# A change to a kernel

A Trainium2 kernel in Tile. Each change is traced through the code before it is run; then its result is given, and at the end why.

## The inputs

From the reference program:

~~~python
D_MODEL = 1024
BATCH = 1
SEQ = 1024
DEPTH = 1
GRID_W = 64
N_META = 16
EPS = 1e-6
NA_HEADS = 8
NA_HEAD_DIM = 64
NA_WIDTH = NA_HEADS * NA_HEAD_DIM
NA_WIN_H = 8
NA_WIN_W = 16
HG_HEADS = 4
HG_DK = 128
HG_DV = 128
HG_KDIM = HG_HEADS * HG_DK
HG_VDIM = HG_HEADS * HG_DV
HG_CHUNK = 16
D_FF = 4 * D_MODEL
IN_SPLIT = (NA_WIDTH, NA_WIDTH, NA_WIDTH,
            HG_KDIM, HG_KDIM, HG_KDIM, HG_VDIM, HG_VDIM,
            D_MODEL, D_MODEL)
IN_COLS = sum(IN_SPLIT)
kernel_name = "hybrid_natten_hgrn2_griffin_block"
_drawn_inputs = setup_inputs
def setup_inputs(seed: int = 0) -> dict:
    key = jax.random.key(seed)
    ks = jax.random.split(key, 14)
    f32 = jnp.float32
    nrm = lambda k, shape, s: jax.random.normal(k, shape, f32) * s
    return {
        "x": nrm(ks[0], (BATCH, SEQ, D_MODEL), 1.0),
        "meta_tokens": nrm(ks[1], (N_META, D_MODEL), 1.0),
        "w_in": nrm(ks[2], (DEPTH, D_MODEL, IN_COLS), D_MODEL ** -0.5),
        "w_na_out": nrm(ks[3], (DEPTH, NA_WIDTH, D_MODEL), NA_WIDTH ** -0.5),
        "w_hg_out": nrm(ks[4], (DEPTH, HG_VDIM, D_MODEL), HG_VDIM ** -0.5),
        "w_o": nrm(ks[5], (DEPTH, D_MODEL, D_MODEL), D_MODEL ** -0.5),
        "w_up": nrm(ks[6], (DEPTH, D_MODEL, D_FF), D_MODEL ** -0.5),
        "w_down": nrm(ks[7], (DEPTH, D_FF, D_MODEL), D_FF ** -0.5),
        "norm_mix": 1.0 + nrm(ks[8], (DEPTH, D_MODEL), 0.05),
        "norm_mlp": 1.0 + nrm(ks[9], (DEPTH, D_MODEL), 0.05),
        "norm_final": 1.0 + nrm(ks[10], (D_MODEL,), 0.05),
        "hg_norm": 1.0 + nrm(ks[11], (DEPTH, HG_VDIM), 0.05),
        "na_rpb": nrm(ks[12], (DEPTH, NA_HEADS, 2 * NA_WIN_H - 1, 2 * NA_WIN_W - 1), 0.1),
        "hg_lb_logits": nrm(ks[13], (2, DEPTH + 1, HG_KDIM), 0.5),
    }
def setup_inputs(seed=0):
    import zlib
    import numpy as np
    out = dict(_drawn_inputs(seed))
    spreads = {}
    factors = {'hg_norm': 3.246, 'na_rpb': 8.0, 'hg_lb_logits': 3.418}
    for name, (base, spread) in spreads.items():
        noise = np.random.default_rng([zlib.crc32(name.encode()), seed]).standard_normal(out[name].shape)
        drawn = base * np.exp(spread * noise) if base else spread * noise
        out[name] = __import__('jax').numpy.asarray(drawn.astype(out[name].dtype))
    for name, factor in factors.items():
        out[name] = (out[name] * factor).astype(out[name].dtype)
    return out
~~~

## The kernel

This version passes the check below. Parts that the changes do not touch are left out, as marked.

~~~python
from contextlib import ExitStack
import numpy as np
import concourse.bass as bass
import concourse.tile as tile
from concourse import mybir
from concourse.masks import make_identity
from concourse._compat import with_exitstack
F32 = mybir.dt.float32
F32R = mybir.dt.float32r
I32 = mybir.dt.int32
AF = mybir.ActivationFunctionType
ALU = mybir.AluOpType
AX = mybir.AxisListType
AP = bass.AP
PSUM = bass.MemoryType.PSUM
P = 128
D = 1024
KC = D // P
T = 1024
TH = 512
NM = 16
ROWS = 16
NSTRIP = 8
NPAIR = 4
NHG = 4
DFF = 4096
EPS = 1e-6
BIG = 1e30
C_QN, C_KN, C_VN, C_Q, C_ZF, C_ZB, C_I, C_G, C_GN, C_GH = (
    0, 512, 1024, 1536, 2048, 2560, 3072, 3584, 4096, 5120)
# ... lines 31 to 37 stand in the diff
    a = t[:, 0:1]
# ... lines 39 to 45 stand in the diff
    up_s, wps = ExitStack(), ExitStack()
    up = up_s.enter_context(tc.tile_pool(name="up", bufs=1))
    padp = ctx.enter_context(tc.tile_pool(name="padp", bufs=1, side="right"))
    padp.tile([P, 56], F32, name="pad")
    wp = wps.enter_context(tc.tile_pool(name="wp", bufs=2))
    banks = {"mm": ctx.enter_context(tc.tile_pool(name="ps_mm", bufs=2, space=PSUM))}
    ps_stack = ExitStack()
    mm_cycle = []
    def psum_pools(**bufs):
        ps_stack.close()
        mm_cycle[:] = ["mm"] * 2 + ["mx"] * bufs.get("mx", 0)
        for tag, n in bufs.items():
            banks[tag] = ps_stack.enter_context(
                tc.tile_pool(name=f"ps_{tag}", bufs=n, space=PSUM, reuse_waits="tile"))
    def bank(tag, name):
        return banks[tag].tile([P, 4, P], F32, tag=tag, name=name)
    ctx.callback(ps_stack.close)
    psum_pools(mx=1, a=3, b=2)
    ident = cp.tile([P, P], F32, name="ident")
    make_identity(nc, ident)
    half_c = cp.tile([P, 8], F32, name="half")
    pool.memset(half_c, -0.5)
    gain_sb = cp.tile([P, NHG], F32, name="gain_sb")
    lb_sb = cp.tile([P, 2, NHG], F32, name="lb_sb")
    oml_sb = cp.tile([P, 2, NHG], F32, name="oml_sb")
    def mm_tile(n=512, name="mm"):
        mm_cycle.append(mm_cycle.pop(0))
        return bank(mm_cycle[-1], name).rearrange("p a b -> p (a b)")[:, :n]
    def rsqrt_mean(dst, ssq, n, tmp):
        pool.tensor_scalar(tmp, ssq, 1.0 / n, EPS, op0=ALU.mult, op1=ALU.add)
        pool.tensor_tensor(dst, tmp, half_c[:tmp.shape[0], :tmp.shape[1]], op=ALU.pow)
    def split(hi, lo, src):
        act.copy(hi, src)
        dve.tensor_tensor(lo, src, hi.bitcast(F32), op=ALU.subtract)
    def norm_transpose(sp_pool, src, g_bc, dst, c0, n, nbuf):
        ssq = sp_pool.tile([P, 1], F32, tag="ssq", name="ssq", bufs=4)
        rs = sp_pool.tile([P, 1], F32, tag="rs", name="rs", bufs=4)
        tm = sp_pool.tile([P, 1], F32, tag="rtm", name="rtm", bufs=4)
        a = sp_pool.tile([P, D], F32, tag="na", name="na", bufs=nbuf)
        act.activation(a[:n], src, AF.Square, accum_out=ssq[:n])
        rsqrt_mean(rs[:n], ssq[:n], D, tm[:n])
        dve.scalar_tensor_tensor(a[:n], src, rs[:n], g_bc[:n], op0=ALU.mult, op1=ALU.mult)
        for j in range(2):
            pt = bank("a", "pt")
            for k in range(4):
                pe.transpose(pt[:, k, :n], a[:n, (4 * j + k) * P:(4 * j + k + 1) * P], ident[:n, :n])
            hi = dst[0][:, 4 * j:4 * j + 4, c0:c0 + n]
            lo = dst[1][:, 4 * j:4 * j + 4, c0:c0 + n]
            act.copy(hi, pt[:, :, :n])
            dve.tensor_tensor(lo, pt[:, :, :n], hi.bitcast(F32), op=ALU.subtract)
    def load_block(src, kc, scale=None, eng=dve):
        raw = wp.tile([P, KC, P], F32, tag="raw", name="raw")
        hi = wp.tile([P, KC, P], F32R, tag="hi", name="hi")
        lo = wp.tile([P, KC, P], F32R, tag="lo", name="lo")
        sp.dma_start(raw[:, :kc], src.rearrange("(k p) c -> p k c", p=P))
        if scale is None:
            act.copy(hi[:, :kc], raw[:, :kc])
            eng.tensor_tensor(lo[:, :kc], raw[:, :kc], hi[:, :kc].bitcast(F32), op=ALU.subtract)
        else:
            act.mul(hi[:, :kc], raw[:, :kc], scale)
            dve.scalar_tensor_tensor(
                lo[:, :kc].rearrange("p k c -> p (k c)"), raw[:, :kc].rearrange("p k c -> p (k c)"), scale,
                hi[:, :kc].rearrange("p k c -> p (k c)").bitcast(F32), op0=ALU.mult, op1=ALU.subtract)
        return hi, lo
    def mm3(ps, lh, ll, rh, rl, first, last):
        pe.matmul(ps, lh, rh, start=first, stop=False)
        pe.matmul(ps, lh, rl, start=False, stop=False)
        pe.matmul(ps, ll, rh, start=False, stop=last)
# ... lines 114 to 117 left out
    with tc.tile_pool(name="p0", bufs=1) as p0:
        g_bc = p0.tile([P, D], F32, name="g_bc")
        xm = p0.tile([NM, D], F32, name="xm")
        xt = [p0.tile([P, D], F32, tag="xt", name="xt", bufs=8) for _ in range(8)]
        def load_x(i):
            sp.dma_start(xt[i], x[i * P:(i + 1) * P, :])
        load_x(0)
        sp.dma_start(xm, meta)
        sp.dma_start(g_bc, g_mix.rearrange("(o d) -> o d", o=1).broadcast_to([P, D]))
# ... lines 127 to 132 left out
        sp.dma_start(gain_sb, gain)
        norm_transpose(p0, xm, g_bc, aT[0], TH, NM, 3)
        norm_transpose(p0, xt[0], g_bc, aT[0], 0, P, 3)
        for i in range(1, 8):
            norm_transpose(p0, xt[i], g_bc, aT[i // 4], (i % 4) * P, P, 3)
        lt = p0.tile([P, 2, 2, NHG], F32, name="lt")
        sp.dma_start(lt.rearrange("p a b c -> p (a b c)"), lbl)
        mx = p0.tile([P, 2, NHG], F32, name="mx")
        dve.tensor_tensor(mx, lt[:, :, 0], lt[:, :, 1], op=ALU.max)
        pool.tensor_tensor(lt[:, :, 0], lt[:, :, 0], mx, op=ALU.subtract)
        pool.tensor_tensor(lt[:, :, 1], lt[:, :, 1], mx, op=ALU.subtract)
        act.activation(lt.rearrange("p a b c -> p (a b c)"), lt.rearrange("p a b c -> p (a b c)"), AF.Exp)
        pool.tensor_tensor(mx, lt[:, :, 0], lt[:, :, 1], op=ALU.add)
        dve.reciprocal(mx, mx)
        pool.tensor_tensor(lb_sb, lt[:, :, 0], mx, op=ALU.mult)
        pool.tensor_tensor(oml_sb, lt[:, :, 1], mx, op=ALU.mult)
# ... lines 149 to 152 left out
    for hd in range(NHG):
        if hd == 0:
            order += [C_ZF, C_ZB, C_Q]
        order.append(C_I + hd * P)
        if hd + 1 < NHG:
            order += [C_ZF + (hd + 1) * P, C_ZB + (hd + 1) * P]
        order.append(C_G + hd * P)
        if hd + 1 < NHG:
            order.append(C_Q + (hd + 1) * P)
# ... lines 162 to 165 left out
    def proj_steps(col, evac, meta_evac=None):
        hi, lo = block_of(col)
        if col in order[:-1]:
            nxt = order[order.index(col) + 1]
            if nxt not in early:
                early[nxt] = block_of(nxt)
        if meta_evac is not None:
            pieces = [(0, 0, 256, 0, 0), (0, 256, 256 + NM, 256, NM)]
        else:
            pieces = [(0, 0, TH, 0, 0)]
        pieces.append((1, 0, TH, TH, 0))
        for h, c0, n, t0, nm in pieces:
            ps = mm_tile(n)
            for k in range(KC):
                mm3(ps, hi[:, k], lo[:, k], aT[h][0][:, k, c0:c0 + n], aT[h][1][:, k, c0:c0 + n],
# ... lines 181 to 183 left out
            evac(ps[:, :n - nm], t0, n - nm)
# ... lines 185 to 189 left out
    def block_sums(k, tiles):
# ... lines 191 to 195 left out
        def minus(v, r, a, b):
            pool.tensor_tensor(r, a, b, op=ALU.subtract)
# ... lines 198 to 205 left out
    def gates_of(hd, hp, tiles):
# ... lines 207 to 209 left out
        fm = hp.tile([P, NM], F32, tag="fm", name="fm", bufs=2)
        km = hp.tile([P, NM], F32, tag="km", name="km", bufs=2)
        tiles += T0, X0, Y, fm, km
        def gate(d):
            lb = lb_sb[:, d, hd:hd + 1]
            oml = oml_sb[:, d, hd:hd + 1]
            def ev(ps, t0, n):
                sf, sn = (hp.tile([P, TH], F32, tag="gt", name=q, bufs=4) for q in ("sf", "sn"))
                act.activation(sf[:, :n], ps, AF.Sigmoid)
                act.activation(sn[:, :n], ps, AF.Sigmoid, scale=-1.0)
                dve.tensor_scalar(T0[:, 1 - d, t0:t0 + n], sf[:, :n], oml, lb, op0=ALU.mult, op1=ALU.add)
                for par in range(2):
                    dst = X0 if par == d else Y
                    dve.tensor_scalar(fap(dst, t0 + par, [[2, n // 2]]), fap(sn, par, [[2, n // 2]]), oml, None,
                                      op0=ALU.mult)
            def mev(ps):
                act.activation(fm, ps, AF.Sigmoid)
                act.activation(km, ps, AF.Sigmoid, scale=-1.0)
                dve.tensor_scalar(fm, fm, oml, lb, op0=ALU.mult, op1=ALU.add)
                dve.tensor_scalar(km, km, oml, None, op0=ALU.mult)
# ... lines 230 to 238 left out
    def hgrn(hd, hp, lmask_get, gates, more):
# ... lines 240 to 244 left out
        for lv in range(NLEV):
            TN = hp.tile([P, 2, n // 2], F32, tag=f"T{lv + 1}", name="TN")
            dve.tensor_tensor(TN.rearrange("p a b -> p (a b)"), fap(TL[-1], 0, [[2, n]]), fap(TL[-1], 1, [[2, n]]),
                               op=ALU.mult)
            TL.append(TN)
# ... lines 250 to 254 left out
        def ev_q(ps, t0, n):
            h = t0 // TH
            act.activation(qs[h], ps, AF.Sigmoid)
            dve.tensor_tensor(qs[h], qs[h], ps, op=ALU.mult)
            q2 = fap(qs[h], 0, [[0, 2], [1, TH]])
            dve.tensor_tensor(QQ[:, :, t0:t0 + TH], T0[:, :, t0:t0 + TH], q2, op=ALU.mult)
        proj(C_Q + hd * P, ev_q)
        V = hp.tile([P, 8, P], F32, tag="V", name="V")
        Vm = hp.tile([NM, P], F32, tag="Vm", name="Vm")
        def ev_v(ps, t0, n):
            vt = tmp("vt")
            dve.tensor_copy(vt[:, :n], ps)
            pt = bank("b", "vpt")
            for j in range(n // P):
                pe.transpose(pt[:, j], vt[:, j * P:(j + 1) * P], ident)
            dve.tensor_copy(V[:, t0 // P:(t0 + n) // P], pt[:, :n // P])
        def mev_v(ps):
            vt = hp.tile([P, NM], F32, tag="vtm", name="vtm")
            act.copy(vt, ps)
            pt = bank("b", "vmpt")
            pe.transpose(pt[:NM, 0], vt, ident)
            act.copy(Vm, pt[:NM, 0])
        gs = hp.tile([P, T], F32, tag="gs", name="gs")
        def ev_g(ps, t0, n):
            act.activation(gs[:, t0:t0 + n], ps, AF.Sigmoid)
            dve.tensor_tensor(gs[:, t0:t0 + n], gs[:, t0:t0 + n], ps, op=ALU.mult)
# ... lines 281 to 283 left out
        else:
            last_g.append((C_G + hd * P, ev_g))
# ... lines 286 to 293 left out
        def score_bank():
            return bank("a", "sc").rearrange("p a b -> p (a b)")
        sc = score_bank()[:, :8 * KG].rearrange("p (g q) -> p g q", q=KG)
        for hf in range(2):
# ... lines 298 to 300 left out
            for c in range(4):
                for i in range(0, P, KG):
                    t = slice(c * P + i, c * P + i + KG)
                    pe.matmul(sc[i:i + KG, 4 * hf + c], kd[:, t], qs[hf][:, t], start=True, stop=True,
                              tile_position=(0, i))
        act.copy(AW, sc)
        X, h, n = X0, 1, T
        for lv in range(NLEV):
# ... lines 309 to 311 left out
            sc = score_bank()[:, :8 * w].rearrange("p (g q) -> p g q", q=w)
            for g in range(8):
                for i in range(0, P, m):
                    t0 = g * P + i
                    if h < KG:
                        q = fap(QQ, t0, [[2 * h, KG // (2 * h)], [T + h, 2], [1, h]])
                    else:
                        q = QQ[:, 0, t0 - h:t0] if i // h % 2 else QQ[:, 1, t0 + h:t0 + 2 * h]
                    pe.matmul(sc[i:i + m, g], X[:, t0:t0 + m], q, start=True, stop=True, tile_position=(0, i))
            between()
            Xn = hp.tile([P, T], F32, tag="X", name="X", bufs=3)
            if lv < NLEV - 1:
# ... lines 324 to 326 left out
                dve.tensor_tensor(fap(Xn, 0, ends), fap(X, 0, ends),
                                   fap(TT, n + 1, [[4, g], [1 - n, 2], [0, h]]), op=ALU.mult)
                pool.tensor_tensor(fap(Y, h, mid3), fap(X, h, mid3),
                                   fap(TT, 0, [[4, g], [n + 3, 2], [0, h]]), op=ALU.mult)
            else:
# ... lines 332 to 335 left out
                act.copy(fap(KF, h, hv), fap(Y, h, hv))
                dve.tensor_tensor(fap(KF, 0, hv), fap(X, 0, hv), fap(TT, n + 1, [[2, b], [0, h]]), op=ALU.mult)
                act.copy(fap(KB, 0, hv), fap(Y, 0, hv))
                pool.tensor_tensor(fap(KB, h, hv), fap(X, h, hv), fap(TT, 0, [[2, b], [0, h]]), op=ALU.mult)
            for hf in range(2):
                qa = fap(QQ, hf * TH, [[2 * h, n // 4], [T + h, 2], [1, h]])
                dve.tensor_tensor(qa, qa, fap(TT, hf * n // 2 + 1, [[2, n // 4], [n - 1, 2], [0, h]]), op=ALU.mult)
            if h < KG:
                dve.copy_predicated(AW, lmask_sb[:, lv:lv + 1, :].broadcast_to([P, 8, KG]), sc)
                if 2 * h == KG:
                    for i in range(0, P, KG):
                        act.copy(A[i:i + KG, :, i:i + KG], AW[i:i + KG])
            else:
                for i in range(0, P, h):
                    o = i - h if i // h % 2 else i + h
                    act.copy(A[i:i + h, :, o:o + h], sc[i:i + h])
# ... lines 352 to 354 left out
        tl, n, h = fm, NM, 1
        while h < NM:
            pool.tensor_tensor(fap(km, 0, [[2 * h, n // 2], [1, h]]), fap(km, 0, [[2 * h, n // 2], [1, h]]),
                               fap(tl, 1, [[2, n // 2], [0, h]]), op=ALU.mult)
            if n > 2:
                t2 = hp.tile([P, 8], F32, tag="tm", name="tm", bufs=3)
                pool.tensor_tensor(t2[:, :n // 2], fap(tl, 0, [[2, n // 2]]), fap(tl, 1, [[2, n // 2]]), op=ALU.mult)
# ... lines 362 to 364 left out
        kmT = hp.tile([NM, P], F32, tag="kmT", name="kmT")
        pt = bank("b", "kmpt")
        pe.transpose(pt[:NM, 0], km, ident)
        act.copy(kmT, pt[:NM, 0])
        SF = hp.tile([P, 8, P], F32, tag="SF", name="SF")
        SB = hp.tile([P, 8, P], F32, tag="SB", name="SB")
        pu = bank("b", "pum")
        pe.matmul(pu[:, 0], kmT, Vm, start=True, stop=True)
        act.copy(SF[:, 0], pu[:, 0])
        for src, hf, order in ((KF, 0, range(4)), (KB, 1, range(3, -1, -1)), (KF, 1, range(4)),
                               (KB, 0, range(3, -1, -1))):
            pt = bank("a", "kpt")
            for c in order:
                pe.transpose(pt[:, c], src[:, hf * TH + c * P:hf * TH + (c + 1) * P], ident)
            kt = hp.tile([P, 4, P], F32, tag="KT", name="KT", bufs=2)
            dve.tensor_copy(kt, pt)
            pu = bank("b", "pu")
            for c in order:
                g = 4 * hf + c
                if g == (7 if src is KF else 0):
                    continue
                pe.matmul(pu[:, c], kt[:, c], V[:, g], start=True, stop=True)
                if src is KF:
                    dve.scalar_tensor_tensor(SF[:, g + 1], SF[:, g], TC[:, 1, g:g + 1], pu[:, c],
                                             op0=ALU.mult, op1=ALU.add)
                elif g == 7:
                    act.copy(SB[:, 6], pu[:, c])
                else:
                    dve.scalar_tensor_tensor(SB[:, g - 1], SB[:, g], TC[:, 0, g:g + 1], pu[:, c],
                                             op0=ALU.mult, op1=ALU.add)
        pos = {}
        for hf in (1, 0):
            po = pos[hf] = bank("b", "po")
            for c in range(3, -1, -1):
                g = 4 * hf + c
                pe.matmul(po[:, c], A[:, g], V[:, g], start=True, stop=False)
                pe.matmul(po[:, c], QQ[:, 1, g * P:(g + 1) * P], SF[:, g], start=False, stop=(g == 7))
                if g < 7:
                    pe.matmul(po[:, c], QQ[:, 0, g * P:(g + 1) * P], SB[:, g], start=False, stop=True)
        list(more)
        yield
        for hf in (1, 0):
            po = pos[hf]
            sq = tmp("sq").rearrange("p (c v) -> p c v", v=P)
            act.activation(sq, po, AF.Square)
            ss = hp.tile([P, 4], F32, tag="ss", name="ss", bufs=2)
            dve.tensor_reduce(ss, sq, axis=AX.X, op=ALU.add)
            st = hp.tile([P, 4], F32, tag="st", name="st", bufs=2)
            rs = hp.tile([P, 4], F32, tag="hrs", name="hrs", bufs=2)
            rsqrt_mean(rs, ss, P, st)
            on = tmp("on").rearrange("p (c v) -> p c v", v=P)
            dve.tensor_tensor(on, po, fap(rs, 0, [[1, 4], [0, P]]), op=ALU.mult)
            pt = bank("a", "opt")
            for c in range(4):
                pe.transpose(pt[:, c], on[:, c], ident)
            ot = hp.tile([P, TH], F32, tag="ot", name="ot", bufs=2)
            dve.scalar_tensor_tensor(ot, pt.rearrange("p c t -> p (c t)"),
                                     gain_sb[:, hd:hd + 1], gs[:, hf * TH:(hf + 1) * TH],
                                     op0=ALU.mult, op1=ALU.mult)
            sp.dma_start(osp[0][hd][:, hf * TH:(hf + 1) * TH], ot)
    with tc.tile_pool(name="hp", bufs=1, reuse_waits="tile") as hp:
        lm = []
        def lmask_get():
            if not lm:
                lm.append(hp.tile([P, NCOL, KG], I32, name="lmask_sb"))
                sp.dma_start(lm[0].rearrange("p l t -> p (l t)"), lmask)
            return lm[0]
        tiles = [[] for _ in range(NHG + 1)]
        ahead = [gates_of(hd, hp, tiles[hd]) for hd in range(NHG)] + [iter(())]
        list(ahead[0])
        prev = None
        for hd in range(NHG):
            cur = hgrn(hd, hp, lmask_get, tiles[hd], ahead[hd + 1])
            next(cur)
            if prev is not None:
                list(prev)
            next(cur)
            prev = cur
        list(prev)
    gfs = ExitStack()
    gfp = gfs.enter_context(tc.tile_pool(name="gfp", bufs=1, side="right", reuse_waits="tile"))
    psum_pools(mx=1, s=2, t=2, b=1)
# ... lines 447 to 462 stand in the diff
            NB = npl.tile([P, 2, 1024], F32, tag="NB", name="NB")
# ... lines 464 to 471 stand in the diff
            def ev_q(ps, t0, n):
                for i in range(2):
                    b = 64 * i
                    hi = strips(QX[i], b, t0, n)
                    act.copy(hi, grid(ps, b))
                    dve.tensor_tensor(strips(QX[i], 64 - b, t0, n), grid(ps, b), hi.bitcast(F32), op=ALU.subtract)
            proj(C_QN + p * P, ev_q)
# ... lines 479 to 566 stand in the diff
                dve.tensor_tensor(dst[:, s - 3:s + 1], ov[:64].rearrange("p s (r c) -> p s r c", c=8),
                                  low.rearrange("p s (r c) -> p s r c", c=8), op=ALU.add)
# ... lines 569 to 575 stand in the diff
                values(*st)
            pool.dma_start(osp[1][p], OT)
    def winograd(eng, a11, a12, a21, a22, s1, s2, s3, s4):
        eng.tensor_tensor(s1, a21, a22, op=ALU.add)
        eng.tensor_tensor(s2, s1, a11, op=ALU.subtract)
        eng.tensor_tensor(s3, a11, a21, op=ALU.subtract)
        eng.tensor_tensor(s4, a12, s2, op=ALU.subtract)
    def chain(ps, lhs, rhs, first):
        for k in range(4):
            c = slice(k * P, (k + 1) * P)
            pe.matmul(ps, lhs[0][:, c], rhs[0][:, k], start=first and k == 0, stop=False, skip_group_check=True)
            pe.matmul(ps, lhs[0][:, c], rhs[1][:, k], start=False, stop=False, skip_group_check=True)
            pe.matmul(ps, lhs[1][:, c], rhs[0][:, k], start=False, stop=k == 3, skip_group_check=True)
    def up_bank(t):
        return bank(t, t).rearrange("p a b -> p (a b)")
    NG = KC
    aV = {"b11": [t[:, :4, :TH] for t in aT[0]], "b21": [t[:, 4:, :TH] for t in aT[0]],
          "t2": [t[:, :4] for t in aT[1]], "b22": [t[:, 4:] for t in aT[1]]}
    g1 = {m: gfp.tile([P, TH], F32, name=f"g1_{m}") for m in reversed(range(NG))}
    def gate_col(c):
        return (C_GH if c < KC else C_GN) + (c % KC) * P
    def flat(t):
        return t.rearrange("p k c -> p (k c)")
    def gate_out(c, h, t, src):
        act.activation(t, src, AF.Sigmoid)
        act.dma_start(gsp[c][:, h * TH:(h + 1) * TH], t)
    def first_gates(ms):
        blocks, ps = [], []
        for m in ms:
            hi, lo = load_block(w_in[:, gate_col(2 * m):gate_col(2 * m) + P], KC)
            blocks.append([[flat(t)[:, q * TH:(q + 1) * TH] for t in (hi, lo)] for q in range(2)])
        for m, b in zip(ms, blocks):
            ps.append(mm_tile())
            chain(ps[-1], b[0], aV["b11"], True)
            act.copy(g1[m], ps[-1])
        for m, b, p in zip(ms, blocks, ps):
            chain(p, b[1], aV["b21"], False)
            gate_out(2 * m, 0, gfp.tile([P, TH], F32, tag="go", name="go", bufs=2), p)
# ... lines 614 to 621 left out
    def second_operand(v):
        for k in range(4):
# ... lines 624 to 626 left out
            sp.dma_start(t, tsp[v][k])
            split(aV[v][0][:, k], aV[v][1][:, k], t)
    w_turn = [0]
    def gate_weights(src):
        w_turn[0] ^= 1
        n = src.shape[1]
        hi, lo = (wp.tile([P, KC, P], F32R, tag=t, name=t) if w_turn[0] else
                  gp.tile([P, KC, P], F32R, tag=t, name=t, bufs=2) for t in ("hi", "lo"))
        hi, lo = flat(hi)[:, :n], flat(lo)[:, :n]
        split(hi, lo, src)
        return [[t[:, q:q + TH] for t in (hi, lo)] for q in range(0, n, TH)]
    def gate_sums(m):
        raw = []
        for q in range(2):
# ... lines 641 to 643 left out
            sp.dma_start(t, w_in[:, c:c + P].rearrange("(k p) c -> p k c", p=P))
            raw.append(flat(t))
# ... lines 646 to 653 left out
    def gate_pair(m, W, before):
# ... lines 655 to 657 left out
        act.copy(p3, pc)
# ... lines 659 to 667 left out
        pool.tensor_tensor(u3, u3, p3, op=ALU.subtract)
# ... lines 669 to 694 left out
    def branch_operand(br):
        for k in range(4):
            raw = wp.tile([P, KC, P], F32, tag="raw", name="raw")
            sp.dma_start(flat(raw), osp[br][k])
            split(*(t[:, 2 * k:2 * k + 2, :TH] for t in osrc[br]), raw.rearrange("p (h a) b -> p h (a b)", h=2))
    branch_operand(0)
    for br, wsrc in enumerate((w_hg, w_na)):
        for jj in range(0, KC, 2):
            raw, hi, lo = (flat(wp.tile([P, KC, P], dt, tag=t, name=t))
                           for t, dt in (("raw", F32), ("hi", F32R), ("lo", F32R)))
            sp.dma_start(raw.rearrange("p (k c) -> p k c", k=4),
                         wsrc[:, jj * P:(jj + 2) * P].rearrange("(k p) c -> p k c", p=P))
            split(hi, lo, raw)
            if br == 0 and jj == 2:
                branch_operand(1)
            for j in (jj, jj + 1):
                sg = sgp.tile([P, T], F32, tag="sg", name="sg")
                sp.dma_start(sg, gsp[8 * br + j])
                for h in range(2):
                    pm = mm_tile()
                    t = slice(h * TH, (h + 1) * TH)
                    for k in range(4):
                        c = slice(k * 2 * P + (j - jj) * P, k * 2 * P + (j - jj + 1) * P)
                        sh, sl = (o[:, 2 * k + h, :TH] for o in osrc[br])
                        mm3(pm, hi[:, c], lo[:, c], sh, sl, k == 0, k == 3)
                    if br == 0:
                        dve.tensor_tensor(mix[:, j, t], pm, sg[:, t], op=ALU.mult)
                    else:
                        dve.tensor_tensor(sg[:, t], pm, sg[:, t], op=ALU.mult)
# ... lines 724 to 733 left out
    def load_rows(src, hi, lo, n):
        raw = wp.tile([P, KC, P], F32, tag="raw", name="raw").rearrange("p a b -> p (a b)")
        sp.dma_start(raw.rearrange("p (k c) -> p k c", k=n), src.rearrange("(k p) c -> p k c", p=P))
        split(hi, lo, raw)
# ... lines 738 to 741 left out
    for k in range(KC):
        for h in range(2):
            split(mT[h][0][:, k, :TH], mT[h][1][:, k, :TH], mix[:, k, h * TH:(h + 1) * TH])
# ... lines 745 to 747 left out
    for i in range(8):
        sp.dma_start(hres[i], x[i * P:(i + 1) * P, :])
    wo[1] = [load_rows(w_o[2 * k * P:(2 * k + 2) * P, TH:], row_tile("wh1", wrp1), row_tile("wl1", wrp1), 2)
             for k in range(4)]
    def wo_rows(i, hc):
        pm = mm_tile()
        h, t = i // 4, (i % 4) * P
        for k in range(KC):
            hi, lo = wo[hc][k // 2]
            c = slice((k % 2) * TH, (k % 2 + 1) * TH)
            mm3(pm, mT[h][0][:, k, t:t + P], mT[h][1][:, k, t:t + P], hi[:, c], lo[:, c], k == 0, k == KC - 1)
        dst = hres[i][:, hc * TH:(hc + 1) * TH]
        dve.tensor_tensor(dst, dst, pm, op=ALU.add)
# ... lines 761 to 770 left out
    sp.dma_start(g2, g_mlp.rearrange("(o d) -> o d", o=1).broadcast_to([P, D]))
    def norm_row(i, dst):
# ... lines 773 to 779 left out
        act.activation(junk, hres[i], AF.Square, accum_out=ssq)
        rsqrt_mean(rs, ssq, D, tm)
        dve.scalar_tensor_tensor(dst, hres[i], rs, g2, op0=ALU.mult, op1=ALU.mult)
        return dst
    def to_variant(tag, src, var, j):
        pt = bank(tag, "pt") if tag else mm_tile().rearrange("p (a b) -> p a b", a=4)
        for k in range(4):
            pe.transpose(pt[:, k], src[:, k * P:(k + 1) * P], ident)
        hi = var[0][:, :, j * P:(j + 1) * P]
        act.copy(hi, pt)
        dve.tensor_tensor(var[1][:, :, j * P:(j + 1) * P], pt, hi.bitcast(F32), op=ALU.subtract)
# ... lines 791 to 816 left out
    def weights(src):
        w_pools.append(w_pools.pop(0))
        hi, lo = (a_tile(w_pools[-1], t, F32R, 4) for t in ("wh", "wl"))
        v = (lambda t: t.rearrange("p (k c) -> p k c", c=P)) if len(src.shape) == 3 else (lambda t: t)
        act.copy(v(hi), src)
        dve.tensor_tensor(v(lo), src, v(hi).bitcast(F32), op=ALU.subtract)
        return hi, lo
    def relu2(dst, src):
        act.activation(dst, src, AF.Relu)
# ... lines 826 to 828 left out
    def first_products(w11, w12, between=lambda: None, tiles=None):
# ... lines 830 to 832 left out
        act.copy(p1, pa)
# ... lines 834 to 837 left out
    def second_half():
        for j in range(4):
# ... lines 840 to 843 left out
            dve.tensor_tensor(b["t1"], b["b12"], b["b11"], op=ALU.subtract)
            dve.tensor_tensor(b["t2"], b["b22"], b["t1"], op=ALU.subtract)
            pool.tensor_tensor(b["t3"], b["b22"], b["b12"], op=ALU.subtract)
            pool.tensor_tensor(b["t4"], b["b21"], b["t2"], op=ALU.subtract)
# ... lines 848 to 855 left out
    def first_weights(m):
        raw = a_tile(upw, "sx", bufs=2, n=D).rearrange("p (k c) -> p k c", c=P)
        sp.dma_start(raw, w_up[:, 2 * m * P:(2 * m + 1) * P].rearrange("(k p) c -> p k c", p=P))
# ... lines 859 to 874 left out
    w_pools.append(upb)
    def raw_tile():
        return rawp.tile([P, KC, 2 * P], F32, tag="raw", name="raw", bufs=2)
    def last_product(m, W, pb, p1, U, S):
# ... lines 879 to 882 left out
        (dve if last else pool).tensor_tensor(S[3], U[2], S[1], op=ALU.subtract)
        (act if last else sp).dma_start(usp[0][m][:, 1], U[2])
        (pool if last else sp).dma_start(usp[3][m // 2][:, m % 2], S[3])
    held = []
    for m in range(NP):
        raw = raw_tile()
        sp.dma_start(raw, w_up[:, 2 * m * P:(2 * m + 2) * P].rearrange("(k p) c -> p k c", p=P))
# ... lines 890 to 900 left out
        def third():
# ... lines 902 to 905 left out
            act.copy(p3, pc)
# ... lines 907 to 919 left out
        pool.tensor_tensor(U[3], U[3], p3, op=ALU.subtract)
# ... lines 921 to 924 left out
        eng, qu, qs = (dve, act, pool) if last else (pool, sp, sp)
        eng.tensor_tensor(S[2], U[0], U[1], op=ALU.subtract)
        eng.tensor_tensor(S[0], U[1], U[3], op=ALU.add)
        eng.tensor_tensor(S[1], S[0], U[0], op=ALU.subtract)
        for q_, v, q, t in ((qu, 0, 0, U[0]), (qu, 2, 0, U[3]), (qs, 2, 1, S[2]), (qs, 1, 1, S[0]), (qs, 1, 0, S[1])):
            q_.dma_start(usp[v][m][:, q], t)
        held.append((m, W, pb, p1, U, S))
    raw = raw_tile().rearrange("p k c -> p (k c)")
    sp.dma_start(raw[:, :D].rearrange("p (q t) -> p q t", q=2), usp[0][0])
    sp.dma_start(raw[:, D:D + TH], w_dn[:P, :TH])
    sp.dma_start(raw[:, D + TH:], w_dn[P:2 * P, :TH])
    step0 = [weights(raw[:, n * TH:(n + 1) * TH]) for n in range(4)]
    last_product(*held[0])
    def mm_pair(ps, a, b, q, j, first, last):
        for n in range(3):
            pe.matmul(ps, a[n == 2][:, q, j * P:(j + 1) * P], b[n == 1][:, q],
                      start=first and n == 0, stop=last and n == 2, skip_group_check=True)
# ... lines 942 to 944 left out
    for q in range(2):
        for j in range(4):
            for n in range(3):
                pe.matmul(bk0[q][j], step0[q][n == 2][:, j * P:(j + 1) * P], step0[2 + q][n == 1],
                          start=n == 0, stop=False, skip_group_check=True)
# ... lines 950 to 968 left out
    def load_w2(m):
        sp.dma_start(w3(m)[:, 1:3], w_rows(m, 1))
    def load_hres(n):
        i, hc = HRES[n]
        acc[i, hc] = half(f"b11_{n}", name="hr")
        sp.dma_start(acc[i, hc], hsp[i][:, hc * TH:(hc + 1) * TH])
    def split2(srcs):
        hi, lo = two("dh", F32R, 4), two("dl", F32R, 4)
        if isinstance(srcs, tuple):
            for q in range(2):
                split(hi[:, q], lo[:, q], srcs[q])
        else:
            split(hi, lo, srcs)
        return hi, lo
    def load_w1(m):
        B11[m] = half(f"b11_{m}")
        sp.dma_start(B11[m], w_dn[2 * m * P:(2 * m + 1) * P, :TH])
        sp.dma_start(w3(m)[:, 0], w_dn[(2 * m + 1) * P:(2 * m + 2) * P, :TH])
    def fetch(ps_, m):
        u = two("ur", bufs=3)
        sp.dma_start(u, usp[ps_][m])
# ... lines 990 to 1005 left out
    def prepare(ps_, m, u):
        if ps_ == 0:
            b = B11[m], w3(m)[:, 0]
        elif ps_ == 1:
            b = two("tt", bufs=2)
            w = w3(m)
            dve.tensor_tensor(b[:, 1], w[:, 1], B11[m], op=ALU.subtract)
            dve.tensor_tensor(b[:, 0], w[:, 2], b[:, 1], op=ALU.subtract)
            pool.tensor_tensor(w[:, 0], w[:, 0], b[:, 0], op=ALU.subtract)
        elif ps_ == 2:
            w = w3(m)
            dve.tensor_tensor(w[:, 1], w[:, 2], w[:, 1], op=ALU.subtract)
# ... lines 1018 to 1029 left out
    def square(i, hc):
# ... lines 1031 to 1033 left out
        act.activation(junk, acc[i, hc], AF.Square, scale=1.0 / 32, accum_out=acc[i, "ssq"][:, hc:hc + 1])
    def finish(i):
# ... lines 1036 to 1040 left out
        for hc in range(2):
            y = acc[i, hc]
            dve.scalar_tensor_tensor(y, y, rs, g3[:, hc * TH:(hc + 1) * TH], op0=ALU.mult, op1=ALU.mult)
            sp.dma_start(out[i * P:(i + 1) * P, hc * TH:(hc + 1) * TH], y)
    def after(ps_, bk):
        for j in range(4):
            if ps_ == 0:
                act.copy(q1[j], bk[0][j])
                dve.tensor_tensor(c5[j], bk[1][j], q1[j], op=ALU.add)
            elif ps_ == 1:
                act.copy(c5[j], bk[1][j])
# ... lines 1052 to 1076 left out
    with tc.manual_schedule(engines={sp.engine, dve.engine, act.engine, pool.engine}):
        us = {n: fetch(*steps[n]) for n in (1, 2)}
        ready = prepare(*steps[1], us.pop(1))
        sp.dma_start(g3, g_fin.rearrange("(o d) -> o d", o=1).broadcast_to([P, D]))
        tail = None
        bk = bk0
        for n, (p_, m) in enumerate(steps):
# ... lines 1084 to 1092 left out
            if p_ < 3:
                multiply(p_, m, bk, cur)
                if m == NP - 1:
                    after(p_, bk)
            elif m < NP // 2 - 2:
                a, b = cur
                for q in range(2):
                    for j in range(4):
                        mm_pair(bk[0][j], a, b, q, j, m == 0 and q == 0, False)
            elif tail is None:
                tail = cur
            else:
                for j in range(4):
                    for e, (a, b) in enumerate((tail, cur)):
                        for q in range(2):
                            mm_pair(bk[0][j], a, b, q, j, False, e == 1 and q == 1)
                    dve.tensor_tensor(acc[j, 1], acc[j, 1], bk[0][j], op=ALU.add)
                    square(j, 1)
                    if j:
                        finish(j - 1)
                finish(3)
            side(p_, m)
def host_arrays(inputs):
    a = {k: np.asarray(v) for k, v in inputs.items()}
    q = np.arange(P)
    r, ci = q // 8, q % 8
    j = np.arange(384)
    js, r2, cj = j // P - 1, (j % P) // 8, j % 8
    dr = np.clip(r2[None, :] - r[:, None] + 7, 0, 14)
    dc = 8 * js[None, :] + cj[None, :] - ci[:, None] + 15
    bias = np.ascontiguousarray(a["na_rpb"][0][:, dr, dc].transpose(1, 0, 2)).reshape(P, 8 * 384)
    lbl = a["hg_lb_logits"].reshape(2, 2, NHG, P).transpose(3, 0, 1, 2).reshape(P, 16)
    s = np.arange(P)
    xr = s[:, None] ^ s[None, :]
    xr = xr[:, :KG] ^ (np.arange(P) // KG * KG)[:, None]
    lmask = np.stack([((xr >> l) == 1) for l in range(NCOL)], 1).astype(np.int32).reshape(P, NCOL * KG)
    rs = np.clip(r - 4, 0, 8)
# ... lines 1130 to 1151 stand in the diff
    nc = _bacc.Bacc("TRN2", target_bir_lowering=False, num_devices=1)
    arrays, args = {}, {}
    for name, a in host_arrays(inputs).items():
        a = np.ascontiguousarray(a)
        arrays[f"in_{name}"] = a
        args[name] = nc.dram_tensor(f"in_{name}", a.shape, mybir.dt.from_np(a.dtype), kind="ExternalInput").ap()
    args["out"] = nc.dram_tensor("out_0", (T, D), F32, kind="ExternalOutput").ap()
    with tile.TileContext(nc) as tc:
        layer(tc, **args)
    r = _run(nc, [arrays], core_ids=[0])
    return r.results[0]["out_0"].reshape(1, T, D)
~~~

## The check

Each version is built for the chip and then run in the instruction-level simulator with its race detector on. The run must end, and the outputs must be finite and agree with the reference within bounds. A version can fail by a data race, a semaphore race, a deadlock, NaN or inf, wrong values, a read of memory that it has not written, or a refusal by the build. The simulator fills memory that was never written with NaN and refuses most reads of bytes that still belong to an earlier tile. Tile gives a tile its slot at its first write; tiles of one tag take their slots in the order in which the code first writes them, while other ready work may be reordered; a deadlock over slots is found when the kernel is built.

## Change 1, to the kernel above

~~~diff
--- before.py
+++ after.py
@@ -31,7 +31,9 @@
 NLEV = 7
 KG = 32
 NCOL = 5
-SW = P + NM
+SW = P + NM // 2
+KO = NM // 2
+KW = 10 * SW
 def fap(t, off, dims):
     while len(t.shape) > 2:
         t = t.rearrange("p a b -> p (a b)") if len(t.shape) == 3 else t.rearrange("p a b c -> p (a b c)")
@@ -39,7 +41,7 @@
     return AP(a.tensor, a.offset + off, [list(a.ap[0])] + [list(d) for d in dims])
 @with_exitstack
 def layer(ctx: ExitStack, tc: tile.TileContext, x, meta, w_in, w_na, w_hg, w_o, w_up, w_dn,
-          g_mix, g_mlp, g_fin, gain, bias, lbl, lmask, wmask, out):
+          g_mix, g_mlp, g_fin, gain, bias, lbl, lmask, wmask, mmask, out):
     nc = tc.nc
     pe, act, dve, pool, sp = nc.tensor, nc.scalar, nc.vector, nc.gpsimd, nc.sync
     cp = ctx.enter_context(tc.tile_pool(name="cp", bufs=1))
@@ -447,16 +449,22 @@
     with (tc.tile_pool(name="npr", bufs=1, side="right", reuse_waits="tile") as npr,
           tc.tile_pool(name="np", bufs=1, reuse_waits="tile") as npl):
         QX = [npl.tile([P, 8, P], F32R, name=f"QX{i}") for i in range(2)]
-        KS = [npl.tile([P, 8, SW], F32R, name=f"KS{i}") for i in range(2)]
-        KL = [npl.tile([P, 8, SW], F32R, name=f"KL{i}") for i in range(2)]
+        KS = [npl.tile([P, KW], F32R, name=f"KS{i}") for i in range(2)]
+        KL = [npl.tile([P, KW], F32R, name=f"KL{i}") for i in range(2)]
         vT = npl.tile([P, 9, P], F32, name="vT")
-        V = npr.tile([P, 9, 2, P], F32R, name="Vn")
+        V = npr.tile([P, 8, 2, P], F32R, name="Vn")
+        VM = npr.tile([P, 2, 4, P], F32R, name="VM")
+        mm_sb = npr.tile([P, 2, 4], F32, name="mm_sb")
+        sp.dma_start(mm_sb.rearrange("p a b -> p (a b)"), mmask)
         pool.memset(KL[0][64:128].bitcast(F32), 0.0)
         pool.memset(KL[1][0:64].bitcast(F32), 0.0)
-        pool.memset(vT[:, 8], 0.0)
-        def strips(t, p0, t0, n, w=None):
+        def strips(t, p0, t0, n):
             a = t[p0:p0 + 64, 0:8, t0 // 8:(t0 + n) // 8]
             return a.rearrange("p s (r c) -> p s r c", c=8)
+        def key_strips(t):
+            return t[:, KO:KO + 8 * SW].rearrange("p (s c) -> p s c", c=SW)[:, :, :P]
+        def key_meta(t):
+            return t.rearrange("p (a h c) -> p a h c", h=2, c=SW)[:, :, :, :KO]
         def grid(ps, p0):
             return ps[p0:p0 + 64].rearrange("p (r s c) -> p s r c", s=8, c=8)
         for p in range(NPAIR):
@@ -464,8 +472,8 @@
             for i in range(2):
                 bs = npl.tile([P, TH], F32, tag="bs", name="bs", bufs=3)[:, :384]
                 sp.dma_start(bs, bias[:, (2 * p + i) * 384:(2 * p + i + 1) * 384])
-                sp.dma_start(NB[:, i, :1008], wmask)
-                for o, j0, m in ((0, 0, 3), (432, 1, 2), (720, 0, 2)):
+                sp.dma_start(NB[:, i, :960], wmask)
+                for o, j0, m in ((0, 0, 3), (408 + KO, 1, 2), (688, 0, 2)):
                     a = NB[:, i, o:o + m * SW].rearrange("p (j c) -> p j c", c=SW)[:, :, :P]
                     pool.tensor_tensor(a, a, bs[:, j0 * P:(j0 + m) * P].rearrange("p (j c) -> p j c", c=P),
                                        op=ALU.subtract)
@@ -479,88 +487,100 @@
             def ev_k(ps, t0, n):
                 for i in range(2):
                     b = 64 * i
-                    hi = strips(KS[i], b, t0, n)
+                    hi = strips(key_strips(KS[i]), b, t0, n)
                     act.copy(hi, grid(ps, b))
-                    act.copy(strips(KS[i], 64 - b, t0, n), grid(ps, b))
-                    dve.tensor_tensor(strips(KL[i], b, t0, n), grid(ps, b), hi.bitcast(F32), op=ALU.subtract)
+                    act.copy(strips(key_strips(KS[i]), 64 - b, t0, n), grid(ps, b))
+                    dve.tensor_tensor(strips(key_strips(KL[i]), b, t0, n), grid(ps, b), hi.bitcast(F32),
+                                      op=ALU.subtract)
             def mev_k(ps):
                 for i in range(2):
                     b = 64 * i
-                    m = ps[b:b + 64].unsqueeze(1).broadcast_to([64, 8, NM])
-                    hi = KS[i][b:b + 64, :, P:]
+                    m = ps[b:b + 64].rearrange("p (h c) -> p h c", c=KO).unsqueeze(1).broadcast_to([64, 5, 2, KO])
+                    hi = key_meta(KS[i])[b:b + 64]
                     act.copy(hi, m)
-                    act.copy(KS[i][64 - b:128 - b, :, P:], m)
-                    dve.tensor_tensor(KL[i][b:b + 64, :, P:], m, hi.bitcast(F32), op=ALU.subtract)
+                    act.copy(key_meta(KS[i])[64 - b:128 - b], m)
+                    dve.tensor_tensor(key_meta(KL[i])[b:b + 64], m, hi.bitcast(F32), op=ALU.subtract)
             proj(C_KN + p * P, ev_k, mev_k)
             def ev_vn(ps, t0, n):
                 for i in range(2):
                     act.copy(strips(vT, 64 * i, t0, n), grid(ps, 64 * i))
             def mev_vn(ps):
-                act.copy(vT[:, 8, P - NM:], ps)
+                v8 = vT[:, 8].rearrange("p (a c) -> p a c", c=2 * NM)
+                for o, m, n in ((0, 0, NM), (NM, KO, KO), (NM + KO, 0, KO)):
+                    act.copy(v8[:, :, o:o + n], ps[:, m:m + n].unsqueeze(1).broadcast_to([P, 4, n]))
             proj(C_VN + p * P, ev_vn, mev_vn)
-            for b in (0, 4, 8):
+            for b in (0, 4):
                 pt = bank("t", "vpt")
-                m = min(4, 9 - b)
-                for j in range(m):
+                for j in range(4):
                     pe.transpose(pt[:, j], vT[:, b + j], ident)
-                src = pt[:, :m].rearrange("p j (i d) -> p j i d", i=2)
-                act.copy(V[:, b:b + m, :, :64], src)
-                dve.tensor_tensor(V[:, b:b + m, :, 64:], src, V[:, b:b + m, :, :64].bitcast(F32), op=ALU.subtract)
+                src = pt.rearrange("p j (i d) -> p j i d", i=2)
+                act.copy(V[:, b:b + 4, :, :64], src)
+                dve.tensor_tensor(V[:, b:b + 4, :, 64:], src, V[:, b:b + 4, :, :64].bitcast(F32), op=ALU.subtract)
+            pt = bank("t", "vmt")
+            pe.transpose(pt[:, 0], vT[:, 8], ident)
+            vh = npr.tile([P, P], F32R, tag="vh", name="vh")
+            vl = npr.tile([P, P], F32, tag="vl", name="vl")
+            split(vh, vl, pt[:, 0])
+            for q, v in enumerate((vh.bitcast(F32), vl)):
+                for i in range(2):
+                    pool.tensor_tensor(VM[:, i, :, 64 * q:64 * q + 64],
+                                       v[:, 64 * i:64 * i + 64].unsqueeze(1).broadcast_to([P, 4, 64]),
+                                       mm_sb[:, q].unsqueeze(2).broadcast_to([P, 4, 64]), op=ALU.mult)
             block_sums(p, lambda: npl.tile([P, TH], F32, tag="bs", name="rt", bufs=3))
             po = {}
             OT = npr.tile([P, T], F32, tag="OT", name="OT")
             def scores(s, i):
-                js = [j for j in (s - 1, s, s + 1) if 0 <= j < 8]
-                w = len(js) * SW
-                o = 432 if s == 0 else 720 if s == 7 else 0
+                e = s % 4
+                if e == 0:
+                    po["pr"] = npr.tile([P, 4, 2 * SW + P], F32, tag="pr", name="pr", bufs=2)
+                k0, c0, w, o = ((0, P, 2 * SW, 408) if s == 0 else
+                                (KO + (s - 1) * SW, 0, 2 * SW, 688) if s == 7 else
+                                (KO + (s - 1) * SW, 0, 2 * SW + P, 0))
                 sc = bank("s", "nsc").rearrange("p a b -> p (a b)")
-                ksl = KS[i][:, js[0]:js[-1] + 1].rearrange("p s c -> p (s c)")
-                kll = KL[i][:, js[0]:js[-1] + 1].rearrange("p s c -> p (s c)")
-                pe.matmul(sc[:, :w], QX[i][:, s], ksl, start=True, stop=False)
-                pe.matmul(sc[:, :w], QX[i][:, s], kll, start=False, stop=True)
-                pr = npr.tile([P, 432], F32, tag="pr", name="pr", bufs=5)
+                pe.matmul(sc[:, :w], QX[i][:, s], KS[i][:, k0:k0 + w], start=True, stop=False)
+                pe.matmul(sc[:, :w], QX[i][:, s], KL[i][:, k0:k0 + w], start=False, stop=True)
+                pr = po["pr"]
+                prw = pr[:, e, c0:c0 + w]
                 mn = npr.tile([P, 1], F32, tag="mn", name="mn", bufs=4)
                 sm = npr.tile([P, 1], F32, tag="sm", name="sm", bufs=4)
                 rc = npr.tile([P, 1], F32, tag="rc", name="rc", bufs=4)
-                dve.tensor_tensor_reduce(out=pr[:, :w], in0=sc[:, :w], in1=NB[:, i, o:o + w], scale=1.0,
+                dve.tensor_tensor_reduce(out=prw, in0=sc[:, :w], in1=NB[:, i, o:o + w], scale=1.0,
                                          scalar=3.0e38, op0=ALU.add, op1=ALU.min, accum_out=mn)
-                act.activation(pr[:, :w], pr[:, :w], AF.Exp, bias=mn, scale=-1.0, accum_out=sm)
+                act.activation(prw, prw, AF.Exp, bias=mn, scale=-1.0, accum_out=sm)
                 dve.reciprocal(rc, sm)
-                dve.tensor_scalar(pr[:, :w], pr[:, :w], rc, None, op0=ALU.mult)
-                return js, pr
-            def values(s, i, js, pr):
+                dve.tensor_scalar(prw, prw, rc, None, op0=ALU.mult)
+                return pr
+            def values(s, i, pr):
                 g, e = divmod(s, 4)
                 if e == 0:
-                    po[i] = [npr.tile([P, 22, P], F32R, tag=f"PT{q}", name=f"PT{q}") for q in range(2)]
+                    po[i] = [npr.tile([P, 12, P], F32R, tag=f"PT{q}", name=f"PT{q}") for q in range(2)]
                 PH, PL = po[i]
-                m = len(js)
+                a0, a1 = (1, 3) if s == 0 else (0, 2) if s == 7 else (0, 3)
                 pt = bank("t", "ppt")
-                for k in range(m):
-                    pe.transpose(pt[:, k], pr[:, k * SW:k * SW + P], ident)
-                cen = js.index(s)
-                pe.transpose(pt[:, m], pr[:, cen * SW + NM:cen * SW + NM + P], ident)
-                b0 = 3 * (js[0] - 4 * g) + e + 3
-                if s < 7:
-                    runs = [(0, m + 1, b0)]
-                else:
-                    runs = [(0, m, b0), (m, 1, 4 * e + 9)]
-                for k, n, b in runs:
-                    hi = PH[:, b:b + 3 * n - 2:3]
-                    act.copy(hi, pt[:, k:k + n])
-                    dve.tensor_tensor(PL[:, b:b + 3 * n - 2:3], pt[:, k:k + n], hi.bitcast(F32), op=ALU.subtract)
+                for a in range(a0, a1):
+                    pe.transpose(pt[:, a], pr[:, e, a * SW:a * SW + P], ident)
+                split(PH[:, 3 * e + a0:3 * e + a1], PL[:, 3 * e + a0:3 * e + a1], pt[:, a0:a1])
                 if e < 3:
                     return
+                PM = npr.tile([P, P], F32R, tag="PM", name="PM", bufs=2)
+                pt = bank("t", "pmt")
+                pe.transpose(pt[:64, 0], pr[:, :, P:P + 2 * SW].rearrange("p e (h c) -> p e h c", c=SW)[:, :, :, :KO],
+                             ident)
+                act.copy(PM[:64], pt[:64, 0])
+                dve.tensor_tensor(PM[64:], pt[:64, 0], PM[:64].bitcast(F32), op=ALU.subtract)
                 ov = bank("b", "pov")
-                pe.matmul(ov, V[:, 8, i], PH[:, 9:22:4], start=True, stop=False)
                 for a in range(-1, 5):
                     j = 4 * g + a
                     if 0 <= j < 8:
                         es = [q for q in range(4) if abs(a - q) <= 1]
                         e0, ne = es[0], len(es)
-                        b = 3 * a + e0 + 3
-                        pe.matmul(ov[:, e0:e0 + ne], V[:, j, i], PH[:, b:b + ne], start=False, stop=False)
-                        pe.matmul(ov[:64, e0:e0 + ne], V[:, j, i, :64], PL[:, b:b + ne], start=False, stop=False)
-                pe.matmul(ov, V[:, 8, i], PL[:, 9:22:4], start=False, stop=True)
+                        b = slice(2 * e0 + a + 1, 2 * (e0 + ne - 1) + a + 2, 2)
+                        pe.matmul(ov[:, e0:e0 + ne], V[:, j, i], PH[:, b], start=j == max(0, 4 * g - 1), stop=False,
+                                  skip_group_check=True)
+                        pe.matmul(ov[:64, e0:e0 + ne], V[:, j, i, :64], PL[:, b], start=False, stop=False,
+                                  skip_group_check=True)
+                for q in range(4):
+                    pe.matmul(ov[:, q], VM[:, i, q], PM, start=False, stop=q == 3, skip_group_check=True)
                 low = npr.tile([64, 4, P], F32, tag="low", name="low")
                 dve.tensor_copy(low, ov[64:])
                 dst = OT[64 * i:64 * i + 64].rearrange("p (r s c) -> p s r c", s=8, c=8)
@@ -569,7 +589,7 @@
             steps = [(4 * g + e, i) for g in range(2) for i in range(2) for e in range(4)]
             pend = []
             for st in steps:
-                pend.append((*st, *scores(*st)))
+                pend.append((*st, scores(*st)))
                 if len(pend) > 2:
                     values(*pend.pop(0))
             for st in pend:
@@ -1130,22 +1150,23 @@
     okr = (r2[None, :] >= rs[:, None]) & (r2[None, :] < rs[:, None] + 8)
     rel = 8 * js[None, :] + cj[None, :] - ci[:, None]
     okc = (rel >= -8) & (rel < 8)
-    def variant(parts, centre, cols):
-        m = np.full((P, len(parts), SW), BIG, np.float32)
+    def variant(parts, lead, cols):
+        m = np.zeros((P, 8 + len(parts) * SW), np.float32)
         for n, k in enumerate(parts):
             ok = okr[:, k * P:(k + 1) * P]
             if cols:
                 ok = ok & okc[:, k * P:(k + 1) * P]
-            m[:, n, :P][ok] = 0.0
-            if n == centre:
-                m[:, n, P:] = 0.0
-        return m.reshape(P, -1)
-    wmask = np.concatenate([variant([0, 1, 2], 1, True), variant([1, 2], 0, False), variant([0, 1], 1, False)], 1)
+            m[:, lead + n * SW:lead + n * SW + P] = np.where(ok, 0.0, BIG)
+        return m
+    wmask = np.concatenate([variant([0, 1, 2], 0, True)[:, :408], variant([1, 2], KO, False),
+                            variant([0, 1], 0, False)[:, :272]], 1)
+    mrow = (q % 64 // NM)[:, None] == np.arange(4)[None, :]
+    mmask = np.concatenate([mrow, mrow & (q < 64)[:, None]], 1).astype(np.float32)
     return dict(
         x=a["x"][0], meta=a["meta_tokens"], w_in=a["w_in"][0], w_na=a["w_na_out"][0], w_hg=a["w_hg_out"][0],
         w_o=a["w_o"][0], w_up=a["w_up"][0], w_dn=a["w_down"][0], g_mix=a["norm_mix"][0], g_mlp=a["norm_mlp"][0],
         g_fin=a["norm_final"], gain=a["hg_norm"][0].reshape(NHG, P).T, bias=bias, lbl=lbl,
-        lmask=lmask, wmask=wmask)
+        lmask=lmask, wmask=wmask, mmask=mmask)
 def kernel(**inputs):
     import concourse.bacc as _bacc
     from concourse.bass_utils import run_bass_kernel_spmd as _run
~~~

### Trace

1. Hunks in order.
   - Constants: `SW` becomes 128+8=136, `KO`=8, `KW`=1360. `layer` gains `mmask`.
   - `KS`/`KL` become flat [P,1360]. `V` drops to 8 strips. New `VM`, `mm_sb`; the `vT[:, 8]` memset goes. New `key_strips`, `key_meta`.
   - `NB` holds 960 columns, with offsets 0, 416, 688 for the bias.
   - `ev_k`, `mev_k`, `mev_vn` write the new layouts. `V` transposes run for b=0,4, then a `vmt` bank, `vh`, `vl` and `VM`.
   - `scores`: one `pr` [P,4,400] per four strips, bufs=2. `values`: `PT` has 12 blocks; new `PM`; `ov` accumulates with `start` on a column subset.
   - `pend` tuple shape; host `variant`, `wmask`, `mmask`.

2. Key layout. `key_strips` puts strip s at 8+136s to 136+136s. `key_meta` views 1360 as 5×2×136 and takes the first 8, so block b is at 136b to 136b+8 with half h=b%2. Strip 0 is 8..136, block 1 is 136..144, strip 1 is 144..272. Strip 7 is 960..1088, block 8 is 1088..1096. Columns 1096..1224 and 1232..1360 of `KS` are never written. Does a matmul read them? s=0: k0=0, w=272, so 0..272. s=3: k0=280, w=400, so 280..680. s=6: k0=688, up to 1088. s=7: k0=824, up to 1096. The highest read ends exactly where writing ends. The `KL` halves not written by evacuation are memset over the full width.

3. Operand legality of `mev_k`. `m` is [64,2,8], unsqueezed and broadcast to [64,5,2,8]; `hi` has the same shape. Three free dimensions is what `strips` and `grid` already give to the same engines. One PSUM input only for the DVE subtract, both inputs start at partition b. Legal.

4. Mask and bias. Middle variant: strips at 0, 136, 272, zeros between, cut to 408. First-strip variant: lead 8, width 280, placed at 408, strips at 416 and 552, ending at 688. Last: 272 wide, 688..960. The sum is 960, matching `NB[:, i, :960]`. Bias windows start at 0, 416, 688 with step 136, hitting the same strips. Reads: s=0 uses 408..680 (meta, strip 0, meta, strip 1), s=7 uses 688..960, middle 0..400. Each score row meets meta blocks s and s+1, which are opposite halves, so all 16 meta keys count once with mask 0.

5. `pr` placement. s=0 writes 128..400; middle strips 0..400; s=7 writes 0..272. In each, meta is at 128..136 and 264..272 and centre at 136..264. Is an unwritten part read? Transposes take a·136..a·136+128 for a in 1,2 at s=0, and 0,1 at s=7: both written. The meta transpose reads only the two 8-wide pieces of all four e; all are written by then, since e=3 has been scored and scaled.

6. `pr` slots. `pend` lags by two: group 0's `values(…e=3)` is issued after group 1's e=2 scores. Group 2's first write of `pr` comes after that, and bufs=2 covers groups 0 and 1. No cycle. Each pending tuple carries its own `pr`, so rebinding `po["pr"]` does not redirect a late `values`. `PT` at bufs=1 is rewritten only after the previous group's matmuls in code order.

7. `PH` indices. Written at 3e+a with key strip s-1+a. For key j=4g+a, query e, the needed block is 3e+(a-e+1)=2e+a+1, step 2 in e. The slice is that: a=-1 gives 0; a=0 gives 1,3; a=1 gives 2,4,6; a=4 gives 11. For g=0 index 0 is unwritten but a=-1 is skipped; for g=1 index 11 is unwritten but j=8 is skipped.

8. Does the partial `start` lose sums? g=0: j=0 starts on `ov[:, 0:2]`; j=1 covers 0..2, adds on 0,1 and overwrites 2; j=2 covers 1..3 and overwrites 3. g=1: j=3 starts on column block 0, j=4 covers 0,1, and so on. The Trainium skill's PSUM page says the starting matmul clears the bits of the whole bank in the quadrants it writes, and a later one without it overwrites clear columns and adds on set ones. The start has M=128, all four quadrants, and no second start follows. `PL` writes to `ov[:64]` always follow a `PH` write of those columns. The sole `stop` is on q=3; the same page says that flag has no observable effect, and the group check is skipped.

9. Meta values. The transpose input order is e, h, c: row 16e+8h+c. For even e it is meta 0..15; for odd e it is 8..15, 0..7. Does `vT[:, 8]` agree? Per 32 columns: 0..15 get meta 0..15, 16..23 get 8..15, 24..31 get 0..7. It agrees, as s and e share parity, and rows 64..127 repeat it. All 128 columns are written, so dropping the memset leaves no hole. `PM` rows 0..63 are high, 64..127 low. `VM` high columns use `mrow` on both halves, low columns only rows below 64: Vh·(Ph+Pl) lands in output 0..63 and Vl·Ph in 64..127, which `low` then adds.

10. New operands. `PM[64:]` reads partitions 0..63 of PSUM and SBUF and writes 64..127, the cross-half shape already used for `QX`. GpSimd's `VM` multiply reads only SBUF `vh`, `vl`, `mm_sb`; no PSUM. `VM` is written as F32R, as the matmul needs. The meta transpose has a [P,4,2,8] input: 64 columns over three free dimensions, output [64,128]. Four-dimensional patterns fit the encoding the SBUF page gives; how the builder's shape test treats this form is not printed.

11. Hazards between iterations: `VM`, `V`, `vT` are rewritten for each p, and Tile orders writes after prior matmul reads. Banks: `t` has two, `ppt` and `pmt` rotate, each evacuated before reuse; `ov` holds the single `b`.

12. Space per partition: `KS`/`KL` +3328, `pr` +4160, `V` −1024, `VM` +4096, `vh`/`vl` +1024, `PM` +1024, `PT` −10240, `mm_sb` +32. Net about +2400 bytes. The pool total cannot be formed from the printed lines.

13. Host side: `q` in `host_arrays` is still arange(128); `mmask` is [128,8], matching `mm_sb` flattened; `layer` receives it by name. Nothing found fails. The riskiest new access is the partially started `ov` accumulation, closed by `start=j == max(0, 4 * g - 1)` with the bank-wide clear. Remaining doubt is space and the multi-dimensional transpose. The forecast is a pass.

Verdict before the run: it passes the check (chance of passing: 80 in 100).

### Result

The version was refused by the build.

~~~text
AssertionError: matmul: the stationary operand (lhsT) lowers to [[1600, 128], [400, 4], [136, 2], [1, 8]], which must be a [K, M] pattern with exactly one free dimension (got 4 dims including the partition dim); slice or rearrange lhsT so its free dims merge (the compiler back end: "RHS AP can only have one free dimension")
  line 1181, in kernel: layer(tc, **args)
  line 594, in layer: values(*pend.pop(0))
  line 567, in values: pe.transpose(pt[:64, 0], pr[:, :, P:P + 2 * SW].rearrange("p e (h c) -> p e h c", c=SW)[:, :, :, :KO],
~~~

## Trying a fix

The build refuses the stationary operand of the `pmt` transpose because it has three free dimensions where one is required. In the message, 1600 is the partition row of `pr` (4 strips of 2 * 136 + 128 = 400), [400, 4] walks `e`, [136, 2] walks `h` over `SW`, and [1, 8] walks the `KO` columns. No two neighbours merge: 8 columns do not fill 136, and 2 * 136 does not fill 400. The change set this off by transposing the meta pieces of four strips straight out of `pr`. Step 10 raised the shape as a doubt without deciding it. A repair can put the 64 columns side by side before the transpose, in the same e, h, c order. Changing the layout of `pr` would also disturb the contiguous score writes, so a gather copy is smaller. The other printed transposes and stationary slices of the change have one free dimension.

~~~diff
--- before.py
+++ after.py
@@ -565,6 +565,8 @@
                 PM = npr.tile([P, P], F32R, tag="PM", name="PM", bufs=2)
                 pt = bank("t", "pmt")
-                pe.transpose(pt[:64, 0], pr[:, :, P:P + 2 * SW].rearrange("p e (h c) -> p e h c", c=SW)[:, :, :, :KO],
-                             ident)
+                pg = npr.tile([P, P], F32, tag="vl", name="pg")[:, :64]
+                act.copy(pg.rearrange("p (e h c) -> p e h c", h=2, c=KO),
+                         pr[:, :, P:P + 2 * SW].rearrange("p e (h c) -> p e h c", c=SW)[:, :, :, :KO])
+                pe.transpose(pt[:64, 0], pg, ident)
                 act.copy(PM[:64], pt[:64, 0])
                 dve.tensor_tensor(PM[64:], pt[:64, 0], PM[:64].bitcast(F32), op=ALU.subtract)
~~~

`pg` is a plain [128, 64] operand, and its columns keep the order that `vT[:, 8]` expects. The copy has three free dimensions, like the strip copies. It reuses tag `vl`, whose earlier tile is finished once `VM` is built, so it adds no space and no slot cycle in code order. The remaining risks are hidden behind the refusal: the pool total, which cannot be formed from the printed lines, the partly started `ov` sums and the `PM[64:]` write. A pass is likelier than not. Chance of passing: 77 in 100.

The patched version passed the check.

The run confirms that the dense `pg` is accepted and that nothing hidden behind the refusal fails the check; the patched version was not run on a chip. The patch cures the fault: the same 64 columns reach the array in the same order. It gives up the direct read of `pr` for a ScalarE copy, and, through the single `vl` slot, each gather waits for the previous transpose. The printed code shows no other place to mend.

## Why change 1 failed

The deciding rule comes from the message: lhsT must be a [K, M] pattern with exactly one free dimension. A `pe.transpose` falls under it because its data is the stationary operand. Before the change these lines met the rule by their form: each transpose in `values` took 128 contiguous columns of `pr`, and the meta keys lay inside such a run beside the centre strip, so no gather across strips was needed.

On a chip. The build refuses this version, so no program exists and nothing reaches a chip.

The trace in hindsight. Step 10 stopped short of the deciding rule. It rightly read the transpose's input as having "64 columns over three free dimensions" and added "Four-dimensional patterns fit the encoding the SBUF page gives". That encoding is general to operands; it does not settle what the build accepts as a stationary one. Step 10 did note that the builder's shape test was not printed. The error is in step 13, which carried that as residual doubt and forecast a pass.

The printed code offered a warning. The other printed transposes pass a flat slice or a whole tile, such as `pr[:, e, a * SW:a * SW + P]`, and the printed matmul stationaries reduce to one run: `V[:, j, i]` is 128 contiguous columns. The Trainium skill's TensorE page adds that a transpose is a matmul with the data as one operand.

Step 2 says that the highest read ends exactly where writing ends, but by its own block formula block 9 is also written, at 1224..1232. Its conclusion stands, since everything below 1096 is written and no read goes past that.

Step 6 also places one call a step late: `pend` pops at length three, so group 0's `values` at e == 3 is issued after group 1's e=1 scores, not its e=2 scores. Its conclusion stands, since the third `pr` group of a pair is allocated after the first is consumed. Step 12's doubt about space did not come true: the patched version builds, and `pg` shares the slot of `vl`.

To carry over. When a change feeds a strided multi-dimensional view to a PE transpose or as a matmul's lhsT, compute the steps and check that the free dimensions merge into one; a pattern that fits the general operand encoding may still be refused there.
